# A change to a kernel

A Trainium2 kernel in raw Bass for eight cores. Each change is traced through the code before it is run; then its result is given, and at the end why.

## The inputs

From the reference program:

~~~python
D_MODEL = 1024
BATCH = 1
SEQ = 512
DEPTH = 2
Q_BLOCK = 128
SB_HEADS = 8
SB_HEAD_DIM = 64
MLA_HEADS = 8
MLA_NOPE_DIM = 64
MLA_ROPE_DIM = 32
MLA_V_DIM = 64
MLA_Q_RANK = 768
MLA_KV_RANK = 256
ROPE_THETA = 10000.0
CONV_WIDTH = D_MODEL
CONV_K = 3
D_FF = 2816
LN_EPS = 1e-5
RMS_EPS = 1e-6
DEEPNORM_ALPHA = (2 * DEPTH) ** 0.25
DEEPNORM_BETA = (8 * DEPTH) ** -0.25
N_EVEN = (DEPTH + 1) // 2
N_ODD = DEPTH // 2
SB_WIDTH = SB_HEADS * SB_HEAD_DIM
MLA_WIDTH = MLA_HEADS * MLA_V_DIM
MIX_IN_SPLITS = (SB_WIDTH, 2 * SB_WIDTH, 3 * SB_WIDTH,
                 3 * SB_WIDTH + MLA_Q_RANK, 3 * SB_WIDTH + MLA_Q_RANK + MLA_KV_RANK)
MIX_IN_WIDTH = 3 * SB_WIDTH + MLA_Q_RANK + MLA_KV_RANK + MLA_ROPE_DIM
kernel_name = "hybrid_stickbreak_mla_shortconv_macaron"
_drawn_inputs = setup_inputs
def setup_inputs(seed: int = 0) -> dict:
    key = jax.random.key(seed)
    ks = jax.random.split(key, 16)
    n = lambda k, shape: jax.random.normal(k, shape, jnp.float32)
    mix_out_in = SB_WIDTH + MLA_WIDTH
    return {
        "x": n(ks[0], (BATCH, SEQ, D_MODEL)),
        "ln_g": 1.0 + 0.02 * n(ks[1], (DEPTH, 3, D_MODEL)),
        "ln_b": 0.02 * n(ks[2], (DEPTH, 3, D_MODEL)),
        "ffn_w_gate": _dense(ks[3], (DEPTH, 2, D_MODEL, D_FF), D_MODEL),
        "ffn_w_up": _dense(ks[4], (DEPTH, 2, D_MODEL, D_FF), D_MODEL),
        "ffn_w_down": _dense(ks[5], (DEPTH, 2, D_FF, D_MODEL), D_FF, DEEPNORM_BETA),
        "mix_w_in": _dense(ks[6], (N_EVEN, D_MODEL, MIX_IN_WIDTH), D_MODEL),
        "mla_q_norm_g": 1.0 + 0.02 * n(ks[7], (N_EVEN, MLA_Q_RANK)),
        "mla_w_uq": _dense(ks[8], (N_EVEN, MLA_Q_RANK, MLA_HEADS * (MLA_NOPE_DIM + MLA_ROPE_DIM)), MLA_Q_RANK),
        "mla_kv_norm_g": 1.0 + 0.02 * n(ks[9], (N_EVEN, MLA_KV_RANK)),
        "mla_w_ukv": _dense(ks[10], (N_EVEN, MLA_KV_RANK, MLA_HEADS * (MLA_NOPE_DIM + MLA_V_DIM)), MLA_KV_RANK),
        "mix_w_out": _dense(ks[11], (N_EVEN, mix_out_in, D_MODEL), mix_out_in, DEEPNORM_BETA),
        "conv_w_in": _dense(ks[12], (N_ODD, D_MODEL, 3 * CONV_WIDTH), D_MODEL),
        "conv_w": _dense(ks[13], (N_ODD, CONV_K, CONV_WIDTH), CONV_K),
        "conv_w_out": _dense(ks[14], (N_ODD, CONV_WIDTH, D_MODEL), CONV_WIDTH, DEEPNORM_BETA),
    }
def setup_inputs(seed=0):
    import zlib
    import numpy as np
    out = dict(_drawn_inputs(seed))
    spreads = {}
    factors = {'mla_q_norm_g': 8.0, 'mla_kv_norm_g': 8.0}
    for name, (base, spread) in spreads.items():
        noise = np.random.default_rng([zlib.crc32(name.encode()), seed]).standard_normal(out[name].shape)
        drawn = base * np.exp(spread * noise) if base else spread * noise
        out[name] = __import__('jax').numpy.asarray(drawn.astype(out[name].dtype))
    for name, factor in factors.items():
        out[name] = (out[name] * factor).astype(out[name].dtype)
    return out
~~~

## The kernel

This version passes the check below. Parts that the changes do not touch are left out, as marked.

~~~python
from contextlib import ExitStack
import numpy as np
import concourse.bass as bass
from concourse import mybir
F32 = mybir.dt.float32
F32R = mybir.dt.float32r
ALU = mybir.AluOpType
ACT = mybir.ActivationFunctionType
AX = mybir.AxisListType
CORES = 8
P = 128
S = 512
D = 1024
F = 2816
KT = D // P
TT = S // P
FT = F // P
HALF = D // 2
OWN = S // CORES
HALO = 2
R = OWN + HALO
UNIT = 2048
SLOTS = 3
CHUNK = 256
CHUNKS = F // CHUNK
# ... lines 26 to 28 left out
SPLIT_STAGE = 4
LN_EPS = 1e-5
RMS_EPS = 1e-6
SB_W = 512
# ... lines 33 to 35 left out
ROT = ROPE // 2
MQ = HD + ROPE
Q_RANK = 768
QK = Q_RANK // P
KV_RANK = 256
KVK = KV_RANK // P
CKV = KV_RANK + ROPE
# ... lines 43 to 48 stand in the diff
U_GATE_UP, U_DOWN = 0, 2 * CHUNKS
U_CQ = 3 * CHUNKS
U_QSB = U_CQ + 4
U_CKV = U_QSB + 2
U_UQ = U_CKV + 2
U_KSB = U_UQ + 3
U_UKV = U_KSB + 2
# ... lines 56 to 59 left out
U_CONV = U_FFN3 + 3 * CHUNKS
U_COUT = U_CONV + 12
U_FFN4 = U_COUT + 4
# ... lines 63 to 66 left out
for _u in range(U_CKV, U_UQ):
    WIDTH[_u] = 4 * CKV
STAGE_LAST = (U_CQ - 1, U_FFN2 - 1, U_FFN3 - 1, U_CONV - 1, U_FFN4 - 1, UNITS - 1)
BLOCKS = 5
MORE = 9
BLOCK0, MORE0 = SLOTS, SLOTS + BLOCKS
# ... lines 73 to 84 stand in the diff
    slot += [block[PRE_SPLIT[u][0]] for u in sorted(PRE_SPLIT)]
    slot += [0, 1, block[4], 2, 0, 1, block[1], block[4], 2, 0, 1, more[6], more[4], 2, block[2], more[8], 0, 1, more[6],
             block[3], more[0], more[1], block[4], more[2], more[3], more[4], 2, block[0], more[5], block[2], more[7],
             block[1]]
    def by_age(slots):
        return sorted(slots, key=lambda s: max(u for u in range(len(slot)) if slot[u] == s))
    ring, start = by_age(range(FREED0)), len(slot)
    while len(slot) < U_COUT:
# ... lines 93 to 95 left out
    while len(slot) < UNITS:
        s = min(free, key=lambda n: (free[n], n))
        free[s] = len(slot) + 0.5
        slot.append(s)
    return slot, [slot[1:u + 1].count(slot[u]) for u in range(UNITS)]
RAW_SLOT, RAW_FILL = raw_slots()
def w_before(u):
# ... lines 103 to 109 stand in the diff
C_IDENT = 0
C_HALO_FIRST = P
C_MIXER = C_HALO_FIRST + R + -(P + R) % 8
C_TRI, C_ONES, C_OWN_ROWS, C_REST_COLS, C_TRI_OWN = (C_MIXER + P * n for n in range(5))
C_KEEP = C_MIXER + 5 * P
C_PEN = C_KEEP + TT * R
# ... lines 116 to 122 left out
K4 = KT // 2
# ... lines 124 to 145 left out
def build_trunk(nc, x, stream, ln_first, ln_rows, q_norm_g, kv_norm_g, taps_in, consts, out):
    with ExitStack() as ctx:
        at = [16512]
        def place(name, shape, dt, offset=None):
            size = int(np.prod(shape[1:])) * 4
            if offset is None:
                offset = at[0]
                at[0] += size + -size % 32
            return nc.alloc_sbuf_tensor_at(name, shape, dt, offset=offset)
        def sem(name):
            return ctx.enter_context(nc.semaphore(name))
# ... lines 157 to 170 left out
        taps = place("taps", [P, 3, KT], F32)
# ... lines 172 to 187 left out
        xT = place("xT", [P, TT, 2, KT, P], F32R)
        xn = place("xn", [P, TT, D], F32)
        h = place("h", [P, FT, S], F32)
        left_at = at[0]
        h_up = place("h_up", [P, 2, S], F32, left_at)
        more_left_at = left_at + 8448
        tail_at = more_left_at + 4 * UNIT
        KB = 1024
        left_hi = [place(f"left_hi{n}", [P, 2, S], F32R, left_at + at_n) for n, at_n in enumerate((14 * KB, 0))]
        left_lo = [place(f"left_lo{n}", [P, 2, S], F32R, left_at + at_n) for n, at_n in enumerate((18 * KB, 4 * KB))]
        block_at_x = {"B11": z0, "B21": z0 + 8 * KB, "T1": z0 + 16 * KB, "T2": z0 + 24 * KB, "B22": z0 + 32 * KB,
                      "T3": z0 + 40 * KB, "B12": z0 + 84 * KB, "T4": left_at + 4 * KB}
        xb_hi = {b: place(f"{b}_hi", [P, K4, TOK], F32R, o) for b, o in block_at_x.items()}
        xb_lo = {b: place(f"{b}_lo", [P, K4, TOK], F32R, o + 4 * KB) for b, o in block_at_x.items()}
        xb_full = {b: place(f"{b}_full", [P, K4, TOK], F32, block_at_x[b] + 4 * KB) for b in ("T1", "T2", "T3", "T4")}
        xb_full.update({b: place(f"{b}_full", [P, K4, TOK], F32, o) for b, o in (("B11", z0 + 76 * KB),
                                                                              ("B21", z0 + 80 * KB))})
        down0_hi = place("down0_hi", [P, UNIT], F32R, z0)
        down0_lo = place("down0_lo", [P, UNIT], F32R, z0 + 8 * KB)
        pre_hi = {u: place(f"pre_hi{u}", [P, UNIT], F32R, z0 + 52 * KB + 8 * KB * b[1]) for u, b in PRE_SPLIT.items()}
        pre_lo = {u: place(f"pre_lo{u}", [P, UNIT], F32R, z0 + 52 * KB + 8 * KB * b[0]) for u, b in PRE_SPLIT.items()}
        spare_at = z0 + 36 * KB
        cq_nat = place("cq_nat", [P, Q_RANK], F32, spare_at)
        qsb_nat = place("qsb_nat", [P, SB_W], F32, spare_at + 3 * KB)
        q_nat = place("q_nat", [P, HEADS, MQ], F32, spare_at + 5 * KB)
        rot = [place(f"rot{n}", [P, HEADS * ROT], F32, spare_at + 8 * KB + 512 * n) for n in range(4)]
        qT_sb = place("qT_sb", [P, GROUP, PW], F32, spare_at + 10 * KB)
        block_at = z0 + 52 * KB
        kT_sb = place("kT_sb", [P, GROUP, S], F32, block_at)
        v_sb = place("v_sb", [P, TT, SB_W], F32, block_at + 8 * KB)
        kT_mla = place("kT_mla", [P, HEADS, S], F32, block_at + 16 * KB)
        v_mla = place("v_mla", [P, TT, SB_W], F32, block_at + 32 * KB)
        qT_mla = place("qT_mla", [P, HEADS, R], F32, spare_at + 12 * KB + 64)
        ckv_nat = place("ckv_nat", [P, TT, CKV], F32, tail_at)
        ckvT_hi = place("ckvT_hi", [P, KVK, S], F32R, gb_at)
        ckvT_lo = place("ckvT_lo", [P, KVK, S], F32R, gb_at + 4 * KB)
        sticks = [place(f"stick{g}", [P, TT, GW], F32, at_g) for g, at_g in enumerate((tail_at, left_at + 4224))]
        sbw = sticks
        prob = [place(f"prob{n}", [P, S], F32, at_n) for n, at_n in
                enumerate((tail_at, tail_at + 2 * KB, tail_at + 4 * KB, spare_at + 8 * KB))]
        pT = [place(f"pT{n}", [P, TT, PAIR, R], F32, left_at + 4224 + 2112 * n) for n in range(2)]
        more_at = [z0 + 8 * KB * n for n in range(4)] + [spare_at, spare_at + 8 * KB, more_left_at, cst_at + 4 * C_MIXER,
                                                       gb_at]
        xo_hi = place("xo_hi", [P, KT, R], F32R, left_at)
        xo_lo = place("xo_lo", [P, KT, R], F32R, left_at + 2112)
        mixT_hi = place("mixT_hi", [P, KT, R], F32R, left_at)
        mixT_lo = place("mixT_lo", [P, KT, R], F32R, left_at + 2112)
        hT_hi = [place(f"hT_hi{n}", [P, 2, R], F32R, left_at + 4224 + 544 * n) for n in range(2)]
        hT_lo = [place(f"hT_lo{n}", [P, 2, R], F32R, left_at + 5312 + 544 * n) for n in range(2)]
        cqT_hi = place("cqT_hi", [P, QK, R], F32R, left_at + 10624)
        cqT_lo = place("cqT_lo", [P, QK, R], F32R, left_at + 12224)
        h_nat = [place(f"h_nat{n}", [P, CHUNK], F32, tail_at + KB * n) for n in range(2)]
        g_nat = place("g_nat", [P, CHUNK], F32, tail_at + 2 * KB)
# ... lines 241 to 248 stand in the diff
        raw += [place(f"raw_block{n}", [P, UNIT], F32, block_at + 8 * KB * n) for n in range(BLOCKS)]
        raw += [place(f"raw_more{n}", [P, UNIT], F32, more_at[n]) for n in range(MORE)]
        raw += [place(f"raw_freed{n}", [P, UNIT], F32, w_at + 8 * KB * (n % 2 * SLOTS + n // 2)) for n in range(2 * SLOTS)]
        ps = ctx.enter_context(nc.psum_tensor("ps", [P, 8, 512], F32))
        ps_flat = ps[:].rearrange("p b n -> p (b n)")
        ident = cst[:, C_IDENT:C_IDENT + P]
# ... lines 255 to 258 left out
        halo_first = cst[0:R, C_HALO_FIRST:C_HALO_FIRST + R]
# ... lines 260 to 278 left out
        unit_done = sem("unit_done")
# ... lines 280 to 291 left out
        xT_hi_done = sem("xT_hi_done")
        xT_ready = sem("xT_ready")
# ... lines 294 to 348 left out
        pT_copied = sem("pT_copied")
        mla_pv_done = sem("mla_pv_done")
        mix_hi_done = sem("mix_hi_done")
        mix_ready = sem("mix_ready")
        g_done = sem("g_done")
        ho_done = sem("ho_done")
# ... lines 355 to 360 stand in the diff
        ub_turned = sem("ub_turned")
        def done(u):
            if u in STAGE_LAST:
                n = STAGE_LAST.index(u)
                return y_done, 2 * TT + 2 * n
            return unit_done, u + 1 - sum(last < u for last in STAGE_LAST)
        def lo_done(u):
            if u in PRE_SPLIT:
                return pre_lo_done, sorted(PRE_SPLIT).index(u) + 1
            return w_lo_done, in_order(u)
        def hi_done(u):
            if u in PRE_SPLIT:
                return pre_hi_done, sorted(PRE_SPLIT).index(u) + 1
            return w_hi_done, in_order(u)
        def split_places(u):
            if u in PRE_SPLIT:
                return pre_hi[u], pre_lo[u]
            return (down0_hi, down0_lo) if u == U_DOWN else (w_hi[u % SLOTS], w_lo[u % SLOTS])
# ... lines 379 to 387 left out
        TURN_BANK = 6
# ... lines 389 to 391 left out
        MLA_S_BANKS, MLA_T_BANKS, MLA_PV_BANKS = (0, 1), (6, 7), (2, 3)
        SB_PV_BANKS = (0, 1)
        CONV_TURN_BANKS = ((3, 6), (7, 0))
        ROWS = {1: R, 2: R, 3: R, 4: OWN, 5: OWN}
        block = ctx.enter_context(nc.Block())
        @block.sync
        def _(sp):
            room = {U_OUT: done(U_UQ + 2), U_OUT + 1: (q_turned, 1), U_OUT + 3: (s_done, GROUP), U_FFN2: done(U_UKV), U_CQ + 3: (left_ready, 3), U_QSB: (left_ready, 7), U_CKV + 1: (left_ready, 11),
                    U_KSB: done(U_CQ + 3),
                    U_FFN2 + 4: (s_done, HEADS), U_FFN2 + 5: (vsb_done, 1), U_FFN2 + 6: (vsb_done, 2), U_FFN2 + 7: (mla_pv_done, GROUP),
                    U_FFN2 + 8: (vsb_done, 3), U_FFN2 + 9: done(U_VSB + 1), U_FFN2 + 12: (z_done, 2), U_FFN2 + 13: (z_done, 2),
                    U_FFN2 + 15: (logw_ready, 2), U_FFN2 + 16: (sb_pv_done, 2)}
            def load_unit(u):
# ... lines 405 to 411 stand in the diff
                    sp.wait_ge(*room[u])
                if u == UNITS - 1:
                    for cut, part in zip(FIRST_CUTS, last_in):
                        sp.dma_start(raw[s][:, cut], stream[u, :, cut]).then_inc(part, 16)
                else:
                    sp.dma_start(raw[s][:, 0:WIDTH[u]], stream[u, :, 0:WIDTH[u]]).then_inc(raw_full[s], 16)
            def load_x(t):
                sp.dma_start(xn[:, t, :], x[t * P:(t + 1) * P, :]).then_inc(x_in[t], 16)
            sp.dma_start(ident, consts[:, C_IDENT:C_IDENT + P]).then_inc(ident_in, 16)
            for half, (cut, part) in enumerate(zip(FIRST_CUTS, first_in)):
                for t in (2 * half, 2 * half + 1):
                    load_x(t)
                sp.dma_start(raw[0][:, cut], stream[0, :, cut]).then_inc(part, 16)
            load_unit(1)
            load_unit(2)
            sp.dma_start(cst[:, P:C_COLS], consts[:, P:C_COLS]).then_inc(consts_in, 16)
            sp.dma_start(taps[:], taps_in).then_inc(consts_in, 16)
            for u in range(SLOTS, UNITS):
                if u == U_DOWN + 2:
                    sp.wait_ge(product_done, products(U_DOWN - 1, D_P3))
                    for t in range(TT):
                        load_x(t)
                if u not in PRE_SPLIT:
# ... lines 435 to 437 left out
            sp.wait_ge(x_done, TT + 2 * OWN_STAGES)
            for half in range(2):
                sp.dma_start(out[:, half * HALF:(half + 1) * HALF],
                             xn[half * OWN:(half + 1) * OWN, 0, 0:HALF]).then_inc(out_stored, 16)
            sp.wait_ge(out_stored, 32)
        @block.tensor
        def _(pe):
# ... lines 445 to 448 left out
            def own_product(bank, n, left, right, first, last):
                return product3(ps[0:R, bank, 0:n], left, right, first, last)
            def own_half(half, bank, n, left, right, first, last):
                rows_h = slice(half * OWN, (half + 1) * OWN)
                return pe.matmul(ps[rows_h, bank, 0:n], left, right, start=first, stop=last,
                                 tile_position=(0, half * OWN), skip_group_check=True)
            def wait_raw(u, parts):
                pe.wait_ge(raw_full[RAW_SLOT[u]], 16 * RAW_FILL[u])
                return raw[RAW_SLOT[u]][:].rearrange("p (k n) -> p k n", k=parts)
            def wait_unit(u):
                pe.wait_ge(*lo_done(u))
            def turn_tile(m, t):
                for kt in range(KT):
                    mm = pe.transpose(ps[:, 2 * t + kt // 4, (kt % 4) * P:(kt % 4 + 1) * P],
                                      xn[:, t, kt * P:(kt + 1) * P], ident)
                    if kt % 4 == 3:
                        mm.then_inc(turned, 1)
            def place_gains(k):
                pe.wait_ge(pick_ready, k)
                if k < SPLIT_STAGE:
# ... lines 469 to 475 left out
            def turn_own(k):
# ... lines 477 to 479 left out
                for kt in range(KT):
# ... lines 481 to 484 left out
                    mm = pe.transpose(ps[:, TURN_BANK + kt // 4, (kt % 4) * n:(kt % 4 + 1) * n],
                                      xn[0:n, 0, kt * P:(kt + 1) * P], ident[0:n, 0:n])
                    if kt % 4 == 3:
                        mm.then_inc(turned, 1)
            def turn_split(k):
# ... lines 490 to 492 left out
                for kt in range(KT // 2):
                    mm = pe.transpose(ps[:, TURN_BANK, kt * P:(kt + 1) * P], xn[:, 0, kt * P:(kt + 1) * P], ident)
# ... lines 495 to 504 left out
            def plain_quarter(u, f, k):
                bank = (1, 5)[u] + 2 * f
                dst = ps[:, bank, k * TOK:(k + 1) * TOK]
                for j in range(2):
                    b = 2 * f + j
                    if u == 0 and k == 0:
                        if f == 0:
                            pe.wait_ge(a_lo_done, j + 1)
                            pe.wait_ge(xb_ready, 3 + j)
                        elif j == 0:
                            pe.wait_ge(w_lo_done, 1)
                    elif u == 0 and f == 0:
                        pe.wait_ge(xb_ready, 7 + j)
                    mm = block_product(dst, left7_hi[u][:, b, :, :], a_lo[u][:, b, :, :], ("B11", "B21", "B12", "B22")[2 * k + j],
                                       j == 0, j == 1)
                return mm
            for _ in range(14):
                pe.matmul(ps[:, 7, 0:P], ident, ident, start=True, stop=True)
            turn_first(0)
            turn_first(1)
            turn_first(2)
            pe.wait_ge(xb_copied, 2)
            plain_quarter(0, 0, 0)
            turn_first(3)
            pe.wait_ge(xb_copied, 4)
            plain_quarter(0, 1, 0)
            plain_quarter(0, 0, 1)
            plain_quarter(0, 1, 1).then_inc(unit_done, 1)
            pe.wait_ge(t_made, 3)
# ... lines 534 to 537 left out
            mm.then_inc(unit_done, 1)
            def product4(u):
# ... lines 540 to 542 left out
                block_product(ps[:, product_banks(u)[2], 0:TOK], left7_hi[u % 2][:, H_A22, :, :],
                              a_lo[u % SLOTS][:, A22, :, :], "T4", False, True).then_inc(unit_done, 1)
            for u in range(FIRST_STRASSEN, U_DOWN):
# ... lines 546 to 563 left out
            product4(U_DOWN - 1)
            def project_down(u, t, half, f, first, last):
                j = u - U_DOWN
# ... lines 567 to 570 left out
            for u in range(U_DOWN, U_CQ - 2):
                wait_unit(u)
                pe.wait_ge(left_ready, u - U_DOWN + 1)
                order = [(t, half) for t in (2, 3, 0, 1) for half in range(2)]
                if u == U_DOWN:
                    order.sort(key=lambda th: th[1])
                for n, (t, half) in enumerate(order):
                    if u == U_DOWN and n % TT == 0:
                        pe.wait_ge(corner_done, corners(U_DOWN - 2 + half, C_21))
                    for f in range(2):
                        mm = project_down(u, t, half, f, u == U_DOWN and f == 0, False)
                mm.then_inc(unit_done, 1)
# ... lines 583 to 589 left out
            def finish_tile(t):
                for half in range(2):
                    for u in (U_CQ - 2, U_CQ - 1) if t else (U_CQ - 1,):
                        for f in range(2):
                            mm = project_down(u, t, half, f, False, u == U_CQ - 1 and f == 1)
                        if u == U_CQ - 2 and (t, half) == (TT - 1, 1):
                            mm.then_inc(unit_done, 1)
# ... lines 597 to 608 left out
            def rank_units(u0, n_units, left, between=None):
                kts = 2 * n_units
                for u in range(u0, u0 + n_units):
                    wait_unit(u)
                    hi, lo = words(u, 2)
                    for k in range(2):
                        kt = 2 * (u - u0) + k
                        for bank, cut in ((0, slice(0, 512)), (1, slice(512, Q_RANK))):
                            mm = own_product(bank, cut.stop - cut.start, left(kt), (hi[:, k, cut], lo[:, k, cut]),
                                             kt == 0, kt == kts - 1)
                    mm.then_inc(unit_done, 1)
                    if between and u == u0 + 1:
                        between()
            def wide_units(u0, bank, left, between=None, halves_ready=None):
                for u in (u0, u0 + 1):
                    if u > u0 and between:
# ... lines 625 to 632 left out
                    mm.then_inc(unit_done, 1)
# ... lines 634 to 643 left out
            pe.wait_ge(xT_ready, 2)
            rank_units(U_CQ, 4, own_left, lambda: turn_next(2))
            pe.wait_ge(xT_ready, 4)
            wide_units(U_QSB, 2, own_left, lambda: turn_next(3))
            for u in (U_CKV, U_CKV + 1):
# ... lines 649 to 652 left out
                for t in range(TT):
                    if u == U_CKV:
                        pe.wait_ge(xT_ready, 6 if t < 2 else 8)
# ... lines 656 to 660 left out
                mm.then_inc(unit_done, 1)
            pe.wait_ge(cqT_ready, 1)
            rank_units(U_UQ, 3, lambda kt: (cqT_hi[:, kt, :], cqT_lo[:, kt, :]))
            def keys(m, n):
# ... lines 665 to 670 left out
                if m == GROUP - 1:
                    mm.then_inc(unit_done, 1)
                elif n == 1:
                    mm.then_inc(ksb_done, 1)
            def values(t, n):
# ... lines 676 to 683 left out
                if t == TT - 1:
                    mm.then_inc(unit_done, 1)
# ... lines 686 to 696 left out
            def latent_values(t):
# ... lines 698 to 703 left out
                mm.then_inc(mv_done if t < TT - 1 else unit_done, 1)
# ... lines 705 to 817 left out
            def out_unit(n):
# ... lines 819 to 829 left out
                if n < 3:
                    mm.then_inc(unit_done, 1)
# ... lines 832 to 857 left out
            def own_ready(k, half):
                pe.wait_ge(xT_ready, 2 * TT + 2 * (k - 2) + half + 1)
# ... lines 860 to 862 left out
            def own_ffn(k, base, nth):
# ... lines 864 to 867 left out
                def gate_up(u, i, k0):
# ... lines 869 to 874 left out
                    mm.then_inc(unit_done, 1)
                def turn_hidden(i):
                    pe.wait_ge(ho_done, CHUNKS * nth + i + 1)
                    for f in range(2):
                        mm = pe.transpose(ps[:, 2 + i % 2, f * rows_n:(f + 1) * rows_n],
                                          h_nat[i % 2][0:rows_n, f * P:(f + 1) * P], ident[0:rows_n, 0:rows_n])
                    mm.then_inc(ho_turned, 1)
                def down(i):
# ... lines 883 to 893 left out
                    if not last:
                        mm.then_inc(unit_done, 1)
# ... lines 896 to 910 left out
            def last_ffn():
                a, b, d = ffn_units(U_FFN4)
                def gate_up(u, i, k0):
                    w = wait_raw(u, 4)
                    for q in range(4):
                        kt = k0 + q
                        for n in range(2):
                            mm = own_half(n, i % 2, CHUNK, xo_own[:, kt, :], w[:, q, n * CHUNK:(n + 1) * CHUNK],
                                          kt == 0, kt == KT - 1)
                    mm.then_inc(unit_done, 1)
                def turn_hidden(i):
                    pe.wait_ge(ho_done, 2 * CHUNKS + i + 1)
                    for f in range(2):
                        mm = pe.transpose(ps[:, 2 + i % 2, f * OWN:(f + 1) * OWN],
                                          h_nat[i % 2][0:OWN, f * P:(f + 1) * P], ident[0:OWN, 0:OWN])
                    mm.then_inc(ho_turned, 1)
                def down(i):
# ... lines 928 to 934 left out
                    for f in range(2):
                        if last:
                            pe.wait_ge(last_in[f], 16)
                        for half in range(2):
                            mm = own_half(half, Y_BANKS[5][half], HALF, hT_own[i % 2][:, f, :],
# ... lines 940 to 942 left out
                    if not last:
                        mm.then_inc(unit_done, 1)
# ... lines 945 to 968 left out
            def conv_out(u):
                w, last = wait_raw(u, 2), u == U_FFN4 - 1
                for k in range(2):
                    kt = 2 * (u - U_COUT) + k
                    for half in range(2):
                        mm = own_half(half, Y_BANKS[4][half], HALF, mix_own[:, kt, :],
                                      w[:, k, half * HALF:(half + 1) * HALF], kt == 0, kt == KT - 1)
                        if kt == KT - 1:
# ... lines 977 to 1000 stand in the diff
            conv_out(U_COUT + 3)
            turn_split(4)
            last_ffn()
        @block.scalar
        def _(act):
            steps = [0]
            def step(inst):
# ... lines 1008 to 1014 stand in the diff
                if W_BEFORE[u] is not None:
                    act.wait_ge(*done(W_BEFORE[u]))
                if u in PRE_SPLIT:
                    act.wait_ge(left_ready, 2 * PRE_SPLIT[u][1] + 3)
                act.activation(split_places(u)[0][:, 0:WIDTH[u]], raw[s][:, 0:WIDTH[u]],
                               ACT.Copy).then_inc(hi_done(u)[0], 1)
            def turn_hi(m, t):
                for half in range(2):
                    act.wait_ge(turned, 2 * m + half + 1)
                    act.activation(xT[:, t, 0, 4 * half:4 * half + 4, :],
                                   ps[:, 2 * t + half, :].rearrange("p (k n) -> p k n", k=4),
                                   ACT.Copy).then_inc(xT_hi_done, 1)
            def turn_own_hi(k):
                for half in range(2):
                    act.wait_ge(turned, 4 * TT + 2 * (k - 1) + half + 1)
                    act.activation(xo_hi[:, 4 * half:4 * half + 4, :],
                                   ps[:, TURN_BANK + half, 0:4 * ROWS[k]].rearrange("p (k n) -> p k n", k=4),
                                   ACT.Copy).then_inc(xT_hi_done, 1)
            def move_high():
                act.activation(xn[OWN:P, 0, 0:HALF], xn[0:OWN, 0, HALF:D], ACT.Copy).then_inc(high_moved, 1)
            def swap_stats(k):
                act.wait_ge(half_stats, k - SPLIT_STAGE + 1)
                act.activation(stats[OWN:P, 1, :], stats[0:OWN, 0, :], ACT.Copy).then_inc(stats_swapped, 1)
            def turn_split_copy(k):
                act.wait_ge(turned, 4 * TT + 2 * k)
                for half in range(2):
                    act.activation(xo_own[:, 4 * half:4 * half + 4, :],
                                   ps[:, TURN_BANK, :].rearrange("p (k h n) -> p h k n", k=4, h=2)[:, half, :, :],
                                   ACT.Copy).then_inc(xT_ready, 1)
            def left_high(j):
                act.wait_ge(h_done, FT if j == 1 else 2 * j + 2)
                if j >= 2:
                    act.wait_ge(*done(U_DOWN + j - 2))
                act.activation(left_hi[j % 2][:], h[:, 2 * j:2 * j + 2, :], ACT.Copy).then_inc(left_hi_done, 1)
            def first_block_hi(t, half):
# ... lines 1050 to 1052 left out
                act.activation(xb_hi[block][:, :, cut], ps[:, 2 * t + half, :].rearrange("p (k n) -> p k n", k=K4),
                               ACT.Copy).then_inc(xb_hi_done, 1)
            def first_block_copy(t, half):
                act.wait_ge(xb_ready, 2 * t + half + 1)
                block = ("B11", "B21")[half] if t < 2 else "T3"
                act.activation(xb_full[block][:, :, t % 2 * P:(t % 2 + 1) * P],
                               ps[:, 2 * t + half, :].rearrange("p (k n) -> p k n", k=K4),
                               ACT.Copy).then_inc(xb_copied, 1)
            def blocks_hi(u, dst, src, signal):
                act.activation(left7_hi[u % 2][:, dst, :, :], blocks4(u)[:, src, :, :], ACT.Copy).then_inc(signal, 1)
# ... lines 1063 to 1084 left out
            for n, block in enumerate(("T1", "T3", "T2", "T4")):
                act.wait_ge(t_made, n + 1)
                act.activation(xb_hi[block][:], xb_full[block][:], ACT.Copy).then_inc(xb_hi_done, 1)
            def a_high(u):
                act.wait_ge(raw_full[RAW_SLOT[u]], 16 * RAW_FILL[u])
                act.wait_ge(*(done(u - 2) if u - 2 < FIRST_STRASSEN else (product_done, products(u - 2, D_P2))))
                blocks_hi(u, slice(H_A11, H_A12 + 1), slice(A11, A12 + 1), a_hi_done)
            def rest_high(u):
                act.wait_ge(*done(u - 2))
                blocks_hi(u, slice(H_A22, H_A22 + 1), slice(A22, A22 + 1), a_hi_done)
                act.wait_ge(sums_ready, u - FIRST_STRASSEN + 1)
                act.activation(left7_hi[u % 2][:, H_S1:H_S4 + 1, :, :], sums[u % 2][:], ACT.Copy).then_inc(w_hi_done, 1)
            def keep_part(u, f, k, n):
                act.wait_ge(product_done, products(u, n))
                act.activation(tile_of(u, f)[:, k * TOK:(k + 1) * TOK], ps[:, product_banks(u)[0], 0:TOK],
                               ACT.Copy).then_inc(part_kept, 1)
            act.wait_ge(*done(0))
# ... lines 1102 to 1104 left out
            for u in range(FIRST_STRASSEN, U_DOWN):
                if u < U_DOWN - 1:
# ... lines 1107 to 1139 left out
            act.wait_ge(*done(U_QSB - 1))
# ... lines 1141 to 1144 left out
            act.wait_ge(*done(U_CKV - 1))
            act.activation(qsb_nat[0:R, :], ps[0:R, 2, :], ACT.Copy, scale=HD ** -0.5).then_inc(qsb_copied, 1)
            split_hi(U_UQ)
            act.wait_ge(cq_turned, 1)
            act.activation(cqT_hi[:], ps[:, 3, 0:QK * R].rearrange("p (k n) -> p k n", k=QK),
                           ACT.Copy).then_inc(cqT_hi_done, 1)
            split_hi(U_UQ + 1)
            split_hi(U_UQ + 2)
            act.wait_ge(*done(U_UQ - 1))
# ... lines 1154 to 1158 left out
            act.wait_ge(*done(U_KSB - 1))
            act.activation(q_nat[0:R, :, 0:HD], ps[0:R, 0, :].rearrange("p (h n) -> p h n", h=HEADS),
                           ACT.Copy).then_inc(qn_copied, 1)
            split_hi(U_UKV)
            act.wait_ge(ckv_turned, 1)
            act.activation(ckvT_hi[:], ps[:, 4:4 + KVK, :], ACT.Copy).then_inc(ckvT_hi_done, 1)
            act.activation(kT_mla[HD:MQ, :, :], ps[HD:MQ, 6, :].unsqueeze(1).broadcast_to([ROPE, HEADS, S]),
                           ACT.Copy).then_inc(kr_placed, 1)
            def keys_copy(m):
                act.wait_ge(ksb_done, m + 1)
                act.activation(kT_sb[:, m, :], ps[:, KSB_BANKS[m], :], ACT.Copy).then_inc(ksb_act, 1)
            def latent_keys_copy(m):
                act.wait_ge(kn_done, m + 1)
                for a in range(2):
                    act.activation(kT_mla[0:HD, 2 * m + a, :], ps[HD * a:HD * a + HD, UKV_BANKS[m % 2], :],
                                   ACT.Copy).then_inc(kn_act, 1)
            def latent_values_copy(t):
                act.wait_ge(mv_done, t + 1)
                act.activation(v_mla[:, t, :], ps[:, UKV_BANKS[t % 2], :], ACT.Copy).then_inc(mv_act, 1)
            def values_copy(t):
                act.wait_ge(vsb_done, t + 1)
                act.activation(v_sb[:, t, :], ps[:, VSB_BANKS[t % 2], :], ACT.Copy).then_inc(vsb_act, 1)
# ... lines 1181 to 1185 left out
            def mla_turned_copy(n):
# ... lines 1187 to 1189 left out
                act.activation(pT[n // PAIR % 2][:, :, n % PAIR, :],
                               ps[:, MLA_T_BANKS[n % 2], 0:TT * R].rearrange("p (t q) -> p t q", t=TT),
                               ACT.Copy).then_inc(pT_copied, 1)
            def mix_high(rows_g, tiles, src):
                act.activation(mixT_hi[rows_g, tiles, :], src, ACT.Copy).then_inc(mix_hi_done, 1)
            def mla_mix_high(b):
                act.wait_ge(mla_pv_done, PAIR * (b + 1))
                for a in range(2):
                    rows_a = slice(HD * a, HD * a + HD)
                    src = ps[rows_a, MLA_PV_BANKS[b], 0:GW].rearrange("p (j a q) -> p j a q", j=PAIR, a=2)
                    mix_high(rows_a, slice(GROUP + PAIR * b, GROUP + PAIR * (b + 1)), src[:, :, a, :])
            def sb_mix_high(g):
                act.wait_ge(sb_pv_done, g + 1)
                for a in range(2):
                    rows_a = slice(HD * a, HD * a + HD)
                    src = ps[rows_a, SB_PV_BANKS[g], 0:GW].rearrange("p (j a q) -> p j a q", j=PAIR, a=2)
                    mix_high(rows_a, slice(PAIR * g, PAIR * (g + 1)), src[:, :, a, :])
            act.preload_act_table_set("natural_log_exp_and_others")
            def softplus(g):
                z = ps[:, 4 * g:4 * g + 4, 0:GW]
# ... lines 1210 to 1259 left out
            def own_ffn(k, base, nth):
                a, b, d = ffn_units(base)
                rows_n = ROWS[k]
                def hidden_hi(i):
                    act.wait_ge(ho_turned, CHUNKS * nth + i + 1)
                    act.activation(hT_hi[i % 2][:], ps[:, 2 + i % 2, 0:2 * rows_n].rearrange("p (f q) -> p f q", f=2),
                                   ACT.Copy).then_inc(hT_hi_done, 1)
                def silu(i):
                    act.wait_ge(*done(b[i]))
# ... lines 1269 to 1275 left out
                    if 1 <= i < CHUNKS - 1:
                        split_hi(d[i - 1] + SLOTS)
                hidden_hi(CHUNKS - 1)
                split_hi(d[CHUNKS - 2] + SLOTS)
                split_hi(d[CHUNKS - 1] + SLOTS)
            turn_own_hi(1)
            own_ffn(2, U_FFN2, 0)
# ... lines 1283 to 1288 stand in the diff
                split_hi(u + SLOTS)
                split_hi(u + 1 + SLOTS)
                act.wait_ge(*done(u + 1))
                if j == 1:
                    act.wait_ge(u_done, 1)
                act.activation(c_nat[0:R, :], ps[0:R, 0, :], ACT.Copy).then_inc(c_copied, 1)
                split_hi(u + 2 + SLOTS)
                split_hi(u + 3 + SLOTS)
                split_hi(u + 4 + SLOTS)
# ... lines 1298 to 1304 stand in the diff
            for i in range(CHUNKS):
                b = ffn_units(U_FFN4)[1]
                act.wait_ge(*done(b[i]))
                act.activation(g_nat[OWN:P, :], ps[0:OWN, i % 2, 0:CHUNK], ACT.Silu).then_inc(g_done, 1)
            swap_stats(5)
        @block.vector
        def _(dve):
            steps = [0]
            def step(inst):
                inst.then_inc(dve_step, 1)
                steps[0] += 1
# ... lines 1316 to 1322 stand in the diff
                hi, lo = split_places(u)
                dve.tensor_tensor(lo[:, cut], raw[RAW_SLOT[u]][:, cut], hi[:, cut],
                                  ALU.subtract).then_inc(lo_done(u)[0], 1)
            def turn_lo(t):
                for half in range(2):
                    dve.wait_ge(xT_hi_done, 2 * t + half + 1)
                    k4 = slice(4 * half, 4 * half + 4)
                    dve.tensor_tensor(xT[:, t, 1, k4, :],
                                      ps[:, 2 * t + half, :].rearrange("p (k n) -> p k n", k=4),
                                      xT[:, t, 0, k4, :], ALU.subtract).then_inc(xT_ready, 1)
            def turn_own_lo(k, u):
                for half in range(2):
                    dve.wait_ge(xT_hi_done, 2 * TT + 2 * (k - 1) + half + 1)
                    k4 = slice(4 * half, 4 * half + 4)
                    dve.tensor_tensor(xo_lo[:, k4, :],
                                      ps[:, TURN_BANK + half, 0:4 * ROWS[k]].rearrange("p (k n) -> p k n", k=4),
                                      xo_hi[:, k4, :], ALU.subtract).then_inc(xT_ready, 1)
# ... lines 1340 to 1343 left out
            def norm_stats(n, rows_n, t, banks, scale, stage):
                rows_ = slice(0, rows_n)
                y0 = 2 * t if stage == 0 else 2 * TT + 2 * (stage - 1)
                for half, cut in enumerate(halves()):
# ... lines 1348 to 1358 left out
            def close_own(k, scale):
                rows_ = slice(0, ROWS[k])
                norm_stats(TT + k - 1, ROWS[k], 0, Y_BANKS[k], scale, k)
                for half, cut in enumerate(halves()):
# ... lines 1363 to 1367 left out
                for half, cut in enumerate(halves()):
# ... lines 1369 to 1372 left out
            def close_split(k, scale):
                xs = xn[:, 0, 0:HALF]
                placed = 4 * (SPLIT_STAGE - 1) + 2 * (k - SPLIT_STAGE)
# ... lines 1376 to 1380 left out
                dve.wait_ge(half_stats, k - SPLIT_STAGE + 1)
                step(dve.tensor_copy(stats[0:OWN, 1, :], stats[OWN:P, 0, :]))
                settle()
                dve.wait_ge(stats_swapped, k - SPLIT_STAGE + 1)
# ... lines 1385 to 1405 left out
            def blocks_lo(u, dst, src, signal):
                dve.tensor_tensor(a_lo[u % SLOTS][:, dst, :, :], blocks4(u)[:, dst, :, :], left7_hi[u % 2][:, src, :, :],
# ... lines 1408 to 1488 left out
            def corner21(u):
                dve.wait_ge(*done(u))
# ... lines 1491 to 1501 left out
            dve.wait_ge(*done(1))
# ... lines 1503 to 1583 left out
            for a in range(2):
                rows_a = slice(HD * a, HD * a + HD)
                dve.tensor_copy(qT_sb[rows_a, :, a * R:(a + 1) * R],
                                ps[rows_a, 2, 0:GW].rearrange("p (m q) -> p m q", m=GROUP)).then_inc(qsb_ready, 1)
# ... lines 1588 to 1591 left out
            def rotate(x1, x2, cos, sin, out1, out2, scratch, ready):
# ... lines 1593 to 1600 left out
                dve.tensor_tensor(out2, c, d, ALU.add).then_inc(ready, 1)
# ... lines 1602 to 1613 left out
            dve.wait_ge(*done(U_KSB - 1))
# ... lines 1615 to 1624 left out
            def keys_copy(m):
                dve.wait_ge(*((ksb_done, m + 1) if m < GROUP - 1 else done(U_KSB + 1)))
# ... lines 1627 to 1632 left out
            def latent_values_copy(t):
                dve.wait_ge(*((mv_done, t + 1) if t < TT - 1 else done(U_UKV)))
                dve.tensor_copy(v_mla[:, t, :], ps[:, UKV_BANKS[t % 2], :]).then_inc(mv_dve, 1)
            def values_copy(t):
                dve.wait_ge(*((vsb_done, t + 1) if t < TT - 1 else done(U_VSB + 1)))
# ... lines 1638 to 1657 left out
            def mla_mix_low(b):
                for a in range(2):
                    rows_a = slice(HD * a, HD * a + HD)
                    src = ps[rows_a, MLA_PV_BANKS[b], 0:GW].rearrange("p (j a q) -> p j a q", j=PAIR, a=2)
                    mix_low(PAIR * b + a, rows_a, slice(GROUP + PAIR * b, GROUP + PAIR * (b + 1)), src[:, :, a, :])
            def sb_mix_low(g):
                for a in range(2):
                    rows_a = slice(HD * a, HD * a + HD)
                    src = ps[rows_a, SB_PV_BANKS[g], 0:GW].rearrange("p (j a q) -> p j a q", j=PAIR, a=2)
# ... lines 1667 to 1683 left out
            dve.tensor_copy(qT_mla[0:MQ, :, :].rearrange("p (b h) q -> p b h q", b=2),
                            ps[0:MQ, 0:2, 0:GW].rearrange("p b (h q) -> p b h q", h=GROUP)).then_inc(qT_ready, 1)
# ... lines 1686 to 1745 left out
            def last_ffn():
                def turned_copy(i):
                    dve.wait_ge(ho_turned, 2 * CHUNKS + i + 1)
                    dve.tensor_copy(hT_own[i % 2][:], ps[:, 2 + i % 2, 0:2 * OWN].rearrange("p (f q) -> p f q",
                                                                                          f=2)).then_inc(hT_ready, 1)
                for i in range(CHUNKS):
# ... lines 1752 to 1754 left out
                    dve.tensor_tensor(h_nat[i % 2][0:OWN, :], g_nat[OWN:P, :], ps[OWN:P, i % 2, 0:CHUNK],
# ... lines 1756 to 1764 left out
            turn_own_lo(3, U_CONV + 1)
            split_lo(U_CONV + 2)
            def conv_half(j):
                u_bank, b_bank = CONV_TURN_BANKS[j]
                u = ps[:, u_bank, 0:GW].rearrange("p (m q) -> p m q", m=GROUP)
                dve.wait_ge(ub_turned, 2 * j + 1)
                dve.wait_ge(u_done, 2)
                if j == 1:
                    dve.wait_ge(mix_ready, 8 + 1)
                def tap(n, dst):
                    w = taps[:, n, GROUP * j:GROUP * (j + 1)].unsqueeze(2).broadcast_to([P, GROUP, OWN])
                    step(dve.tensor_tensor(dst[:], u[:, :, n:n + OWN], w, ALU.mult))
                    settle()
                tap(0, conv_acc)
                for n in range(1, 3):
# ... lines 1780 to 1788 stand in the diff
                split_lo(u + SLOTS)
                split_lo(u + 1 + SLOTS)
                split_lo(u + 2 + SLOTS)
                dve.wait_ge(c_copied, j + 1)
                dve.wait_ge(*done(u + 3))
                if j == 1:
                    dve.wait_ge(ub_turned, 1)
                dve.tensor_tensor(u_nat[0:R, :], c_nat[0:R, :], ps[0:R, 1, :], ALU.mult).then_inc(u_done, 1)
# ... lines 1797 to 1805 left out
        def _(pool):
            pool.memset(half_neg[:], -0.5).then_inc(pool_ready, 1)
            pool.wait_ge(*done(0))
# ... lines 1809 to 1811 left out
            def pick_rows(k):
                if k > 1:
                    pool.wait_ge(gains_placed, 4 * (k - 1) if k <= SPLIT_STAGE else 4 * (SPLIT_STAGE - 1) + 2)
                if k < SPLIT_STAGE:
                    inst = pool.tensor_copy(pick[:], ident[:, 4 * (k - 1):4 * k].unsqueeze(2).broadcast_to([P, 4, R]))
                else:
                    rows_ = ident[0:GAIN_ROWS, 4 * (k - 1):4 * k]
                    inst = pool.tensor_copy(pick_split[:].rearrange("p c (h n) -> p c h n", h=2),
                                            rows_.rearrange("p (h c) -> p c h", c=2).unsqueeze(3).broadcast_to([GAIN_ROWS, 2, 2, OWN]))
# ... lines 1821 to 1831 left out
            for n, (rows_n, cols) in enumerate(((R, slice(0, 1)), (P, slice(1, 1 + TT)))):
# ... lines 1833 to 1844 left out
            for k in range(1, OWN_STAGES + 1):
                pick_rows(k)
                root(TT + k - 1, ROWS[k] if k < SPLIT_STAGE else P)
def tokens(core):
    place = core * OWN + np.concatenate([np.arange(OWN), np.arange(-HALO, 0), np.arange(OWN, S - HALO)])
    return place % S
def shape_constants(core):
    token, query = tokens(core), core * OWN + np.concatenate([np.arange(OWN), np.arange(-HALO, 0)])
# ... lines 1853 to 1859 left out
    order = np.arange(P) + np.where(np.arange(P) < OWN, 2 * S, np.where(np.arange(P) < R, S, 0))
# ... lines 1861 to 1869 left out
    c[0:OWN, C_HALO_FIRST + HALO:C_HALO_FIRST + R] = np.eye(OWN)
    c[OWN:R, C_HALO_FIRST:C_HALO_FIRST + HALO] = 0.0 if core == 0 else np.eye(HALO)
    return c
def weight_stream(w):
# ... lines 1874 to 1880 left out
    gate, up, down = w["ffn_w_gate"], w["ffn_w_up"], w["ffn_w_down"]
# ... lines 1882 to 1936 left out
    for core in range(CORES):
# ... lines 1938 to 1947 left out
~~~

## The check

Each version is built for the chip and then run in the instruction-level simulator with its race detector on. The run must end, and the outputs must be finite and agree with the reference within bounds. A version can fail by a data race, a semaphore race, a deadlock, NaN or inf, wrong values, a read of memory that it has not written, or a refusal by the build. The simulator fills memory that was never written with NaN and refuses most reads of bytes that still belong to an earlier tile.

## Change 1, to the kernel above

~~~diff
--- before.py
+++ after.py
@@ -43,6 +43,7 @@
 MLA_SCALE = float(MQ) ** -0.5
 GROUP = HEADS // 2
 GW = GROUP * R
+GATE = SB_W // 2
 PAIR = 2
 PW = PAIR * R
 MASKED = -1e30
@@ -73,12 +74,13 @@
 FREED0 = SLOTS + BLOCKS + MORE
 RAW_SLOTS = FREED0 + 2 * SLOTS
 U_BLOCKS = U_CQ + SLOTS
+GATE_UNITS = [U_CONV + 6 * j + 4 + n for j in range(2) for n in range(2)]
 PRE_SPLIT = {U_CQ + 3: (0, 1), U_QSB: (2, 3)}
 LOAD_EARLY = {U_DOWN + 7: U_CQ + 3, U_DOWN + 9: U_QSB}
 def in_order(u):
-    return u + 1 - sum(v < u for v in PRE_SPLIT)
+    return u + 1 - sum(v < u for v in PRE_SPLIT) - sum(v < u for v in GATE_UNITS)
 def split_last(w):
-    return max(u for u in range(U_COUT) if u % SLOTS == w)
+    return max(u for u in range(U_COUT) if u % SLOTS == w and u not in GATE_UNITS)
 def raw_slots():
     block, more = range(BLOCK0, MORE0), range(MORE0, FREED0)
     slot = [u % SLOTS for u in range(U_BLOCKS)]
@@ -103,7 +105,7 @@
     if u <= U_DOWN or u in PRE_SPLIT:
         return None
     v = u - SLOTS
-    while v in PRE_SPLIT:
+    while v in PRE_SPLIT or v in GATE_UNITS:
         v -= SLOTS
     return max(v, U_DOWN - 1)
 W_BEFORE = [w_before(u) for u in range(U_COUT)]
@@ -241,8 +243,9 @@
         u_nat = place("u_nat", [P, SB_W], F32, tail_at)
         c_nat = place("c_nat", [P, SB_W], F32, tail_at + 2 * KB)
         conv_tap = place("conv_tap", [P, GROUP, OWN], F32, tail_at + 2 * KB)
-        b_nat = place("b_nat", [P, SB_W], F32, tail_at + 4 * KB)
+        b_nat = place("b_nat", [P, GATE], F32, tail_at + 4 * KB)
         conv_acc = place("conv_acc", [P, GROUP, OWN], F32, tail_at + 6 * KB)
+        xb_own = place("xb_own", [P, KT, OWN], F32, left_at + 6400)
         xo_own = place("xo_own", [P, KT, OWN], F32, left_at)
         mix_own = place("mix_own", [P, KT, OWN], F32, left_at + 4224)
         hT_own = [place(f"hT_own{n}", [P, 2, OWN], F32, left_at + 4224 + 512 * n) for n in range(2)]
@@ -355,6 +358,7 @@
         ho_turned = sem("ho_turned")
         hT_hi_done = sem("hT_hi_done")
         hT_ready = sem("hT_ready")
+        xb_copied_own = sem("xb_copied_own")
         c_copied = sem("c_copied")
         b_copied = sem("b_copied")
         u_done = sem("u_done")
@@ -405,7 +409,8 @@
                 s = RAW_SLOT[u]
                 before = [v for v in range(u) if RAW_SLOT[v] == s]
                 if before:
-                    sp.wait_ge(*(lo_done(before[-1]) if U_DOWN <= before[-1] < U_COUT else done(before[-1])))
+                    v = before[-1]
+                    sp.wait_ge(*(lo_done(v) if U_DOWN <= v < U_COUT and v not in GATE_UNITS else done(v)))
                 elif s >= FREED0:
                     sp.wait_ge(*done(split_last((s - FREED0) // 2)))
                 if u in room:
@@ -977,24 +982,43 @@
                             mm.then_inc(y_done, 1)
                 if not last:
                     mm.then_inc(unit_done, 1)
-            def turn_conv(src, ready, bank, j):
-                pe.wait_ge(ready, j + 1)
+            def turn_u(j):
+                pe.wait_ge(u_done, j + 1)
                 for m in range(GROUP):
-                    mm = pe.matmul(ps[:, bank, m * R:(m + 1) * R], src[0:R, m * P:(m + 1) * P], halo_first,
-                                   start=True, stop=True)
+                    mm = pe.matmul(ps[:, CONV_TURN_BANKS[j][0], m * R:(m + 1) * R], u_nat[0:R, m * P:(m + 1) * P],
+                                   halo_first, start=True, stop=True)
                 mm.then_inc(ub_turned, 1)
+            def turn_gate(j):
+                pe.wait_ge(b_copied, j + 1)
+                for c in range(2):
+                    mm = pe.transpose(ps[:, CONV_TURN_BANKS[j][1], c * P:(c + 1) * P], b_nat[:, c * P:(c + 1) * P], ident)
+                mm.then_inc(ub_turned, 1)
+            def gate_units(u0):
+                for u in (u0, u0 + 1):
+                    w = wait_raw(u, 4)
+                    for k in range(4):
+                        kt = 4 * (u - u0) + k
+                        for half in range(2):
+                            mm = own_half(half, 2, GATE, xb_own[:, kt, :], w[:, k, half * GATE:(half + 1) * GATE],
+                                          kt == 0, kt == KT - 1)
+                    mm.then_inc(unit_done, 1)
             for j in range(2):
-                for n, read in enumerate((c_copied, u_done, b_copied)):
+                for n, read in enumerate((c_copied, u_done)):
                     if j == 1:
                         pe.wait_ge(read, 1)
                     wide_units(U_CONV + 6 * j + 2 * n, n, xo_left, None,
                                (lambda half: own_ready(4, half)) if j == n == 0 else None)
                     if j == 1 and n == 0:
-                        turn_conv(b_nat, b_copied, CONV_TURN_BANKS[0][1], 0)
-                turn_conv(u_nat, u_done, CONV_TURN_BANKS[j][0], j)
+                        turn_gate(0)
+                if j == 0:
+                    pe.wait_ge(xb_copied_own, 2)
+                else:
+                    pe.wait_ge(b_copied, 1)
+                gate_units(U_CONV + 6 * j + 4)
+                turn_u(j)
             pe.wait_ge(mix_ready, 8 + 1)
             conv_out(U_COUT)
-            turn_conv(b_nat, b_copied, CONV_TURN_BANKS[1][1], 1)
+            turn_gate(1)
             conv_out(U_COUT + 1)
             pe.wait_ge(mix_ready, 8 + 2)
             conv_out(U_COUT + 2)
@@ -1008,7 +1032,7 @@
                 inst.then_inc(act_step, 1)
                 steps[0] += 1
             def split_hi(u):
-                if u >= U_COUT:
+                if u >= U_COUT or u in GATE_UNITS:
                     return
                 s = RAW_SLOT[u]
                 act.wait_ge(raw_full[s], 16 * RAW_FILL[u])
@@ -1283,6 +1307,10 @@
             turn_own_hi(2)
             own_ffn(3, U_FFN3, 1)
             turn_own_hi(3)
+            for half in range(2):
+                act.activation(xb_own[:, 4 * half:4 * half + 4, :],
+                               ps[:, TURN_BANK + half, 0:4 * R].rearrange("p (k n) -> p k n", k=4)[:, :, 0:OWN],
+                               ACT.Copy).then_inc(xb_copied_own, 1)
             move_high()
             for j in range(2):
                 u = U_CONV + 6 * j
@@ -1298,7 +1326,7 @@
                 if j == 1:
                     act.wait_ge(ub_turned, 2)
                 act.wait_ge(*done(u + 5))
-                act.activation(b_nat[0:R, :], ps[0:R, 2, :], ACT.Copy).then_inc(b_copied, 1)
+                act.activation(b_nat[:], ps[:, 2, 0:GATE], ACT.Copy).then_inc(b_copied, 1)
                 split_hi(u + 5 + SLOTS)
             swap_stats(4)
             turn_split_copy(4)
@@ -1316,7 +1344,7 @@
             def settle():
                 dve.wait_ge(dve_step, steps[0])
             def split_lo(u):
-                if u >= U_COUT:
+                if u >= U_COUT or u in GATE_UNITS:
                     return
                 dve.wait_ge(*hi_done(u))
                 cut = slice(0, WIDTH[u])
@@ -1780,9 +1808,10 @@
                     tap(n, conv_tap)
                     step(dve.tensor_tensor(conv_acc[:], conv_acc[:], conv_tap[:], ALU.add))
                     settle()
-                gate = ps[:, b_bank, 0:GW].rearrange("p (m q) -> p m q", m=GROUP)[:, :, HALO:R]
+                gate = ps[:, b_bank, 0:2 * P].rearrange("p (c h q) -> p h c q", c=2, h=2)
                 dve.wait_ge(ub_turned, 2 * j + 2)
-                dve.tensor_tensor(mix_own[:, GROUP * j:GROUP * (j + 1), :], conv_acc[:], gate,
+                dve.tensor_tensor(mix_own[:, GROUP * j:GROUP * (j + 1), :].rearrange("p (h c) q -> p h c q", h=2),
+                                  conv_acc[:].rearrange("p (h c) q -> p h c q", h=2), gate,
                                   ALU.mult).then_inc(mix_ready, 1)
             for j in range(2):
                 u = U_CONV + 6 * j
~~~

### Trace

1. The diff in order.
 - Constants: `GATE` = 256. `GATE_UNITS` changes `in_order`, `split_last` and `w_before`.
 - Places: `b_nat` shrinks to [128, 256]; `xb_own` is new at `left_at + 6400`. Semaphore `xb_copied_own` is new.
 - SP: the raw-slot reuse wait for gate units.
 - PE: `turn_conv` becomes `turn_u` and `turn_gate`. `gate_units` writes bank 2 from raw fp32 weights, and waits change.
 - ACT: `split_hi` skips gate units. Two copies read banks 6 and 7 into `xb_own`; the `b_nat` copy takes 128 rows.
 - DVE: `split_lo` skips gate units; the gate is read in a new layout.

2. Indices. `U_CQ` = 33 and `U_UQ` = 41. The uses of `U_UKV` (one unit) and `U_VSB` (two) put `U_FFN2` at 53, `U_CONV` at 119 and `U_COUT` at 131. These rest partly on unprinted constants, but the relative result is the same. The gate units are 123, 124, 129 and 130, with remainders 0, 1, 0, 1 modulo 3.

3. Do the split counters still match? `in_order(122)` = 123 − 2 = 121. `in_order(125)` = 126 − 2 − 2 = 122, the next split after 122, since 123 and 124 return early on both engines. `in_order(128)` = 125, also consecutive. `w_before(126)` steps 123 → 120, `w_before(127)` steps 124 → 121, `w_before(125)` = 122. Those are the true last users of the w slots, so this closes.

4. Is freed w space released too early? `split_last(0)` = 126, `split_last(1)` = 127, `split_last(2)` = 128. Units 129 and 130 no longer touch `w_hi` or `w_lo`, and `done(126)` follows PE's last read of slot 0. For a raw slot last held by a gate unit, SP now waits `done(v)`, the PE read, because the unit's own split never comes. A load waits only on earlier units, so no cycle appears here.

5. `xb_own` bytes: 8·64·4 = 2048, from 6400 to 8448, exactly `more_left_at`. `hT_lo1` starts at 5856 and ends at 6384; `mix_own` ends at 6272. The older `pT`, `sticks` and `left_lo` tenants belong to stages finished long before. Each `xb_own` half is written whole before PE passes `pe.wait_ge(xb_copied_own, 2)`. The space is clear.

6. `gate_units`: `wait_raw(u, 4)` gives 4 k-tiles of 512 columns. kt runs 0–3 for the first unit and 4–7 for the second. `own_half` writes rows 0–63 from columns 0–255 and rows 64–127 from columns 256–511 of bank 2. The two groups use different quadrants, and the Trainium skill's PSUM page makes a zero region per bank and quadrant, so their starts do not clear each other. Both operands are F32. For j = 1, `pe.wait_ge(b_copied, 1)` protects bank 2 from the previous read.

7. Is the transpose layout right? `b_nat` row h·64+q, column c·128+p holds token q, channel h·256+c·128+p. After `turn_gate`, partition p, free c·128+h·64+q holds it. The DVE view `p h c q` pairs it with m = 2h + c, which is the `(h c)` split of `conv_acc` and `mix_own`. One input is PSUM and one SBUF. `xb_own` takes columns 0:64 of each 66, the own tokens in `tokens`, where the halo comes after them. Values agree.

8. Turn counters: `turn_u(0)` raises `ub_turned` to 1, `turn_gate(0)` to 2, `turn_u(1)` to 3, `turn_gate(1)` to 4. `conv_half` waits 2j+1 and 2j+2, and ACT rewrites `b_nat` after 2. Bank 6 is rewritten by `turn_gate(0)` after `b_copied` 1, which ACT raises after its `xb_own` copies. Bank 7 is rewritten after `xb_copied_own` 2. So PE is ordered against the new reads.

9. Is DVE ordered against the new reads? ACT's queue now runs `turn_own_hi(3)`: read bank 6, increment `xT_hi_done`; read bank 7, increment it again; then the added loop reads `ps[:, TURN_BANK + half, 0:4 * R]`, bank 6 then bank 7, with no wait in front. DVE's `turn_own_lo(3, U_CONV + 1)` does `dve.wait_ge(xT_hi_done, 2 * TT + 2 * (k - 1) + half + 1)`, that is 13 and then 14, and reads the same bank, all 128 partitions, in its subtract.

10. At 13, DVE may read bank 6 while ACT reads bank 7. ACT's second read of bank 6 needs only ACT's own progress. No printed wait makes it follow DVE's `xT_ready` increment, and nothing makes DVE's bank 6 read wait for `xb_copied_own`, which only PE awaits. Likewise DVE's read of bank 7 after 14 and ACT's second read of bank 7 have no order either way. Both use 264 or 256 columns per partition, so an overlap is plausible on the ordinary schedule.

11. Does a read against a read matter? The Trainium skill's PSUM page says any two of the engines on one bank and quadrant at once raise `PSUM_COLLISION`, ScalarE read with VectorE read included. The existing code orders exactly this pair elsewhere: `first_block_copy` re-reads a bank on ACT only after `act.wait_ge(xb_ready, 2 * t + half + 1)`, where the other readers have finished. The new loop carries no counterpart such as a wait on `xT_ready`. Lines 1340–1343 and 1756–1764 are left out, but ACT's printed neighbours are adjacent and contain no wait, so an unseen DVE line would have to wait for ACT's copies, as on `xb_copied_own`, to close this, which the printed `turn_own_lo` body does not do.

12. Deadlock check on the new waits: `xb_copied_own` needs only `turn_own_hi(3)`. `b_copied` needs `done(u+5)`, raised by `gate_units` before any wait that depends on it. ACT's splits of 125–127 wait on 122, 120 and 121, all finished by PE before they are needed. No cycle shows.

13. Weighing: counters, layout, space and ordering against PE all hold. The one open place is ACT's second read of banks 6 and 7 beside DVE's `turn_own_lo(3)`, unordered on the same banks and quadrants. The forecast is a PSUM bank conflict reported as a race. The remaining doubt is whether the detector counts two reads; if it does not, nothing else found here would stop the version.

Verdict before the run: it fails with a data race (chance of passing: 33 in 100).

### Result

The version failed with a data race.

~~~text
PsumBankConflict: PSUM bank conflict (core 0): Activation READ(ps) and the earlier DVE READ(ps) both use PSUM bank 6, partitions 0-31, and nothing orders them: the earlier instruction is DVE instruction #573 and engine Activation is only synchronized with DVE instructions through #572.
Prior Instruction I-7621 : DVE TensorTensor wait:S[xT_hi_done]>=13 out=[dt.float32r@xo_lo_146_set:[[528, 128], [1, 264]]] in=[dt.float32@ps_set+3072:[[4096, 128], [1, 264]], dt.float32r@xo_hi_145_set:[[528, 128], [1, 264]]] op=AluOpType.subtract  update:S[xT_ready]++1
Current Instruction I-6352 : ACT Activation out=[dt.float32@xb_own_163_set:[[512, 128], [1, 256]]] in=[dt.float32@ps_set+3072:[[4096, 128], [66, 4], [1, 64]], 0, 1, 0] func=ActivationFunctionType.Copy  update:S[xb_copied_own]++1
~~~

## Trying a fix

Steps 9 to 11 found it. Current is ACT's `xb_own` copy, ordered only through DVE #572; earlier is DVE #573, the bank 6 subtract in `turn_own_lo(3, U_CONV + 1)`. Waiting for its `xT_ready` increments, 13 and 14, orders both banks.

~~~diff
--- before.py
+++ after.py
@@ -1309,4 +1309,5 @@
             turn_own_hi(3)
             for half in range(2):
+                act.wait_ge(xT_ready, 2 * TT + 2 * (3 - 1) + half + 1)
                 act.activation(xb_own[:, 4 * half:4 * half + 4, :],
                                ps[:, TURN_BANK + half, 0:4 * R].rearrange("p (k n) -> p k n", k=4)[:, :, 0:OWN],
~~~

Counts 13 and 14 match `own_ready(4, half)` and put each ACT copy behind DVE's subtract from the same bank. DVE needs `xT_hi_done` 13 and 14, already raised by `turn_own_hi(3)`, so no cycle shows unless an unprinted DVE line needs later ACT work. Later `xT_ready` increments follow in order. The main risk is a second fault that stopping at bank 6 hid, in the gate layout or left-out lines. Chance of passing: 85 in 100.

The patched version passed the check.

The run confirms that, with waits for `xT_ready` 13 and 14, nothing is reported for bank 6 or bank 7; no run tested either wait alone, and the patched version was not run on a chip. The patch cures the fault and keeps the whole change. It gives up the overlap of ACT's `move_high()` with DVE's subtracts. The loop could also stand after `move_high()`, with the same waits.

## Why change 1 failed

The rule comes from the message and from the Trainium skill's PSUM page: two engines may not use one bank and quadrant at the same time, reads against reads included. Before the change, ACT read banks 6 and 7 once after the transposes of `turn_own(3)`, and DVE's wait on `xT_hi_done` put its own read after that.

A chip is exposed as well: the page measures ScalarE-read with VectorE-read collisions giving an error and mostly wrong data. No run on a chip shows whether these two overlap in time.

The trace in hindsight. The forecast was right, and by the real cause: steps 9 and 10 found the unordered pair. Step 11 is false where it says ACT's neighbours "contain no wait": `turn_own_hi(3)` contains `act.wait_ge(turned, 4 * TT + 2 * (k - 1) + half + 1)`, 21 and 22. That count comes from the PE transposes that run before the subtract, so it does not place ACT's second read after that subtract, and the finding stands. Step 2 rested partly on left-out constants, as it said. The result settles the doubt of step 13: the detector does count two reads. The bank 7 pair of step 10 was not reported; the patched version waits for 14 there.

To carry over. When a change adds a read or write of a PSUM bank on one engine, check that it is ordered with every access to the same bank and quadrant by another engine, because two reads also conflict.
